# A change to a kernel

A Trainium2 kernel in raw Bass. Each change is traced through the code before it is run; then its result is given, and at the end why.

## The inputs

From the reference program:

~~~python
D_MODEL = 1024
BATCH = 1
SEQ = 256
DEPTH = 2
D_MIX = D_MODEL
D_POOL = D_MIX // 2
POOL_WINDOWS = (2, 4, 8, 16)
N_POOL_GROUPS = len(POOL_WINDOWS)
POOL_GROUP_DIM = D_POOL // N_POOL_GROUPS
D_ATTN = D_MIX - D_POOL
NA_HEAD_DIM = 32
NA_HEADS = D_ATTN // NA_HEAD_DIM
D_IN = D_POOL + 3 * D_ATTN
GRID_W = 64
NA_KH_MAX = 8
NA_KW = 16
D_FF = 4 * D_MODEL
N_EXPERTS = 8
TOP_K = 2
D_FF_EXPERT = (7 * D_MODEL) // 2
MOE_BLOCK = 256
RMS_EPS = 1e-6
N_DENSE = (DEPTH + 1) // 2
N_MOE = DEPTH // 2
kernel_name = 'hybrid_pool_natten_moe_encoder'
_drawn_inputs = setup_inputs
def setup_inputs(seed: int = 0) -> dict:
    key = jax.random.key(seed)
    ks = jax.random.split(key, 17)
    f32 = jnp.float32
    def nrm(k, shape, scale):
        return jax.random.normal(k, shape, f32) * scale
    def gain(k, shape):
        return 1.0 + 0.05 * jax.random.normal(k, shape, f32)
    return {
        'x': nrm(ks[0], (BATCH, SEQ, D_MODEL), 1.0),
        'mix_norm_pre': gain(ks[1], (DEPTH, D_MODEL)),
        'mix_norm_post': gain(ks[2], (DEPTH, D_MODEL)),
        'ffn_norm_pre': gain(ks[3], (DEPTH, D_MODEL)),
        'ffn_norm_post': gain(ks[4], (DEPTH, D_MODEL)),
        'w_in': nrm(ks[5], (DEPTH, D_MODEL, D_IN), D_MODEL ** -0.5),
        'pool_w': nrm(ks[6], (DEPTH, N_POOL_GROUPS, POOL_GROUP_DIM, POOL_GROUP_DIM), POOL_GROUP_DIM ** -0.5),
        'pool_scale': gain(ks[7], (DEPTH, D_POOL)),
        'na_rpb': nrm(ks[8], (DEPTH, NA_HEADS, 2 * NA_KH_MAX - 1, 2 * NA_KW - 1), 0.1),
        'w_out': nrm(ks[9], (DEPTH, D_MIX, D_MODEL), D_MIX ** -0.5),
        'dense_w_gate': nrm(ks[10], (N_DENSE, D_MODEL, D_FF), D_MODEL ** -0.5),
        'dense_w_up': nrm(ks[11], (N_DENSE, D_MODEL, D_FF), D_MODEL ** -0.5),
        'dense_w_down': nrm(ks[12], (N_DENSE, D_FF, D_MODEL), D_FF ** -0.5),
        'moe_router': nrm(ks[13], (N_MOE, D_MODEL, N_EXPERTS), D_MODEL ** -0.5),
        'moe_w_gate': nrm(ks[14], (N_MOE, N_EXPERTS, D_MODEL, D_FF_EXPERT), D_MODEL ** -0.5),
        'moe_w_up': nrm(ks[15], (N_MOE, N_EXPERTS, D_MODEL, D_FF_EXPERT), D_MODEL ** -0.5),
        'moe_w_down': nrm(ks[16], (N_MOE, N_EXPERTS, D_FF_EXPERT, D_MODEL), D_FF_EXPERT ** -0.5),
    }
def setup_inputs(seed=0):
    import zlib
    import numpy as np
    out = dict(_drawn_inputs(seed))
    spreads = {}
    factors = {}
    for name, (base, spread) in spreads.items():
        noise = np.random.default_rng([zlib.crc32(name.encode()), seed]).standard_normal(out[name].shape)
        drawn = base * np.exp(spread * noise) if base else spread * noise
        out[name] = __import__('jax').numpy.asarray(drawn.astype(out[name].dtype))
    for name, factor in factors.items():
        out[name] = (out[name] * factor).astype(out[name].dtype)
    return out
~~~

## The kernel

This version passes the check below. Parts that the changes do not touch are left out, as marked.

~~~python
from contextlib import ExitStack
import concourse.bass as bass
from concourse import mybir
from concourse.alu_op_type import AluOpType as ALU
ACT = mybir.ActivationFunctionType
AX = mybir.AxisListType
F32 = mybir.dt.float32
F32R = mybir.dt.float32r
I32 = mybir.dt.int32
P = 128
D = 1024
DT = D // P
S = 256
NT = S // P
DEPTH = 2
C4 = 512
C2 = 256
HEADS = 16
HD = 32
ROWS, COLS = 4, 64
QC = 32
WIN = 40
WIN0 = 24
KWIN = 16
RPB_H, RPB_R = 15 * 31, 31
# ... lines 26 to 31 left out
NE = 8
CAP = 96
PAIR = 64
ITEM_CAP = (CAP, PAIR, CAP, CAP, PAIR, CAP, CAP, PAIR)
ITEM_RANK = (0, 5, 1, 2, 6, 3, 4, 7)
EXTRA = 5
# ... lines 38 to 40 left out
DJ = D // 4
FT = FH // P
Q = 32
TG = CAP // Q
# ... lines 45 to 66 left out
K_ID, K_TRI, K_ONE = 0, P, 2 * P
# ... lines 68 to 70 left out
K_LT = K_EDGE + 64
# ... lines 72 to 81 left out
def hybrid_encoder(nc, x, mix_pre, mix_post, ffn_pre, ffn_post, w_in, pool_w, pool_scale, rpb,
                   w_out, d_gate, d_up, d_down, router, e_gate, e_up, e_down, consts, out):
    with ExitStack() as ctx:
        def sem(name):
            return ctx.enter_context(nc.semaphore(name))
# ... lines 87 to 109 left out
        pt23 = sb("pt23", [P, 2, D])
        h = sb("h", [P, NT, D])
        hs = sb("hs", [P, NT, D])
# ... lines 113 to 115 left out
        gpost = sb("gpost", [P, D])
# ... lines 117 to 120 left out
        st = sb("st", [P, 64])
# ... lines 122 to 126 left out
        sums = sb("sums", [P, 2, 4])
# ... lines 128 to 135 left out
        pt01 = sb("pt01", [P, 2, D], over="hs")
        assert 4 * RW <= 4 * 2 * D
        rwords = (sb("rwords_a", [P, RW], over="pt23"),
# ... lines 139 to 144 left out
        lgT = sb("lgT", [P, S], over="poolw", skip=4 * (DT * CAP + TG * DJ))
# ... lines 146 to 151 left out
        facc = sb("facc", [P, NT, D], over="prob")
        hid = sb("hid", [P, 2, TG, FJ], over="hT_hi")
        e = hid[:, :, :, :].rearrange("p h s (t r) -> p h s t r", r=Q)
        hidp = sb("hidp", [P, 2, FT, Q], over="hT_hi", skip=4 * 2 * TG * FJ)
        xT = sb("xT", [P, TG, DT, Q], over="poolw")
        y = sb("y", [P, TG, DJ], over="poolw", skip=4 * DT * CAP)
        pickw = sb("pickw", [P, NT, TG * P], over="poolw", skip=4 * (DT * CAP + TG * DJ))
        pick = sb("pick", [P, NT, CAP], over="poolw", skip=4 * (DT * CAP + TG * DJ + NT * TG * P))
        spread = sb("spread", [P, NT, TG, P], over="gpre")
        units = [sb(f"unit{k}", [P, UNIT], over="bias", skip=4 * UNIT * k) for k in range(SLOTS)]
        ident = cst[:, K_ID:K_ID + P]
# ... lines 163 to 172 left out
        before = cst[:, K_LT:K_LT + 64].rearrange("p (e f) -> p e f", e=NE)
# ... lines 174 to 182 left out
        def pt(k):
            t = pt01 if k < 2 else pt23
# ... lines 185 to 195 left out
                else:
                    out_.append((columns_half(src, c), hi.rearrange("p (t n) -> p t n", t=DT),
                                 lo.rearrange("p (t n) -> p t n", t=DT)))
            return out_
# ... lines 200 to 206 stand in the diff
        unit_done = sem("unit_done")
        hi_ready = sem("hi_ready")
        split_ready = sem("split_ready")
        half_done = sem("half_done")
# ... lines 211 to 215 left out
        gpost_landed = sem("gpost_landed")
# ... lines 217 to 221 left out
        squares = sem("squares")
# ... lines 223 to 247 left out
        rms_post = sem("rms_post")
        tile0_done = sem("tile0_done")
        h_ready = sem("h_ready")
# ... lines 251 to 275 left out
        spread_tp = sem("spread_tp")
        spread_ready = sem("spread_ready")
# ... lines 278 to 281 left out
        comb_done = sem("comb_done")
        facc_done = sem("facc_done")
# ... lines 284 to 286 left out
        def load_rwords(eng, layer, quarter):
            n = 4 * layer + quarter
            first = layer * HEADS * RPB_H + 4 * quarter * RPB_H + 7 * RPB_R + RPB_R // 2 - 8
            if layer:
                eng.wait_ge(bias_part, 2 * (n - 1))
            for r in range(ROWS):
                src = bass.AP(rpb.tensor, first - RPB_R * r - (QC - 1), [[1, QC], [1, RW]])
                eng.dma_start(word_buffer(layer, quarter)[QC * r:QC * (r + 1), :], src).then_inc(
                    rwords_landed[layer][quarter], 16)
        def window_delta(eng, link, layer, g, bufs):
            w = 2 << g
            src, n = uT[:, g, :], S + 2 * POOL_PAD
            for k in range(g + 1):
                n -= 1 << k
                dst = bufs[k % 2]
                link(eng.tensor_tensor(dst[:, 0:n], src[:, 0:n], src[:, (1 << k):(1 << k) + n], ALU.add))
# ... lines 303 to 305 left out
            link(eng.tensor_scalar(mean, mean, 1.0 / w, None, ALU.mult))
            ends = bass.AP(src, mean.offset, [list(mean.ap[0]), [S - 8, 2], [1, 8]])
            link(eng.tensor_tensor(ends, ends, edge[:, g], ALU.mult))
            return eng.tensor_tensor(delta[:, g, :], mean, uT[:, g, POOL_PAD:POOL_PAD + S], ALU.subtract)
        MH = 2 * MOE0
        def quad(j):
            return slice(Q * j, Q * (j + 1))
        def bank(half, s):
            return (pa, pb, pc)[s][:, half * C4:half * C4 + FJ]
# ... lines 315 to 328 left out
            return (i - NE) * EXTRA_TURNS + (-(-(NE * UNITS - slot) // SLOTS) + u // EXTRA_SLOTS + 1)
        def ends(i):
            return i * 2 - 6
# ... lines 332 to 339 stand in the diff
            sp.dma_start(h[:, :, :], x[0].rearrange("(t p) n -> p t n", p=P)).then_inc(x_landed, 16)
            sp.dma_start(cst[:, :], consts).then_inc(cst_landed, 16)
            def load(seq, src, tiles):
# ... lines 343 to 369 left out
            def load_unit(i, expert, u):
                part, v = u // DT, u % DT
                if part == 2:
# ... lines 373 to 375 left out
                else:
                    src = (e_gate, e_up)[part][0, expert].rearrange("e (t p) n -> p (e t) n", p=P)[:, v, :]
# ... lines 378 to 392 left out
            sp.wait_ge(rms_post, 2 * 3)
# ... lines 394 to 404 left out
            extra = sp.value_load(plan[0:1, 7:8], min_val=0, max_val=EXTRA)
            with sp.Fori(0, EXTRA) as n:
                with sp.If(n < extra):
# ... lines 408 to 411 left out
            for t in range(NT):
                sp.wait_ge(h_ready, 2 * 3 + t + 1)
# ... lines 414 to 416 left out
        def _(pool):
            steps = [0]
            def link(ins):
                steps[0] += 1
                ins.then_inc(pool_step, 1)
                pool.wait_ge(pool_step, steps[0])
# ... lines 423 to 427 left out
            def load_gpost(n):
                src = (mix_post if n % 2 == 0 else ffn_post)[n // 2]
                if n:
                    pool.wait_ge(h_ready, 2 * n)
                pool.dma_start(gpost[:, :], src.partition_broadcast(P)).then_inc(gpost_landed, 16)
            def build_bias(layer):
                for quarter in range(4):
                    pool.wait_ge(rwords_landed[layer][quarter], 64)
                    for b in range(2):
# ... lines 437 to 440 left out
                        first = 8 * (quarter // 2) + quarter % 2
                        pool.tensor_tensor(biasv[:, first:first + 7:2, b], words, m, ALU.add).then_inc(bias_part, 1)
# ... lines 443 to 557 left out
            pool.memset(facc[:, :, :].rearrange("p t n -> p (t n)"), 0.0).then_inc(facc_done, 1)
            plan_items()
        @block.tensor
        def _(pe):
            mm = pe.matmul
# ... lines 563 to 569 left out
            def transposes(n):
                for t in range(NT):
                    pe.wait_ge(hs_ready, 2 * n + t + 1)
                    bank = (pc, pd)[t]
# ... lines 574 to 579 left out
            def mixing(layer):
# ... lines 581 to 615 left out
                def turn(g):
# ... lines 617 to 662 left out
                if layer == 0:
                    pe.wait_ge(rows_landed, 16)
                    pe.transpose(pb[:, 0:8], rows[:, :], ident[0:8, 0:8]).then_inc(cols_tp, 1)
# ... lines 666 to 689 left out
                for g in range(4):
                    ins = mm(pc[:, g * S:(g + 1) * S], poolw[:, g, :], delta[:, g, :], start=True, stop=True)
# ... lines 692 to 696 left out
            def dense():
                h0 = 2 * MIX_LOADS
                for j, (what, b) in enumerate(DENSE):
                    for c in range(2):
                        parts = split_half(h0 + 2 * j + c)
                        if what == "down":
                            parts = [w.rearrange("p (t n) -> p t n", t=2) for w in parts]
                            pe.wait_ge(dhid_ready, 2 * b + c + 1)
                            for t in range(NT):
                                for f in range(2):
                                    still = [a[:, 2 * c + f, t * P:(t + 1) * P] for a in (dhid_hi, dhid_lo)]
                                    for n in range(2):
                                        ins = product((pa, pb)[t][:, n * C4:(n + 1) * C4], still,
# ... lines 710 to 714 left out
                        else:
# ... lines 716 to 718 left out
                            bank = (pc if what == "gate" else pd)[:, c * C4:(c + 1) * C4]
                            for f in range(2):
                                for dt in range(DT):
                                    if (j, c, f, dt) == (0, 0, 0, 4):
                                        pe.wait_ge(hT_ready, 4 * 2)
                                    ins = product(bank[:, f * S:(f + 1) * S], [w[:, dt, f * P:(f + 1) * P] for w in parts],
                                                  (hT_hi[:, dt, :], hT_lo[:, dt, :]), dt == 0, dt == DT - 1)
                        ins.then_inc(half_done, 1)
            def routing():
                pe.wait_ge(router_landed, 16)
                pe.wait_ge(hT_hi_ready, 4 * 3 + 2)
                for half in range(2):
                    if half:
                        pe.wait_ge(hT_ready, 4 * 3 + 2)
                    for j in range(4):
                        dt = 4 * half + j
                        ins = mm(pb[quad(j), 0:S], router_sb[:, dt, :], hT_full[:, dt, :], start=half == 0, stop=half == 1)
                ins.then_inc(logits_done, 1)
                pe.wait_ge(lgT_ready, 1)
                for t in range(NT):
                    ins = mm(pa[:, t * NE:(t + 1) * NE], lgT[:, t * P:(t + 1) * P], quad_sum, start=True, stop=True)
# ... lines 740 to 742 left out
                mm(pa[:, C4:C4 + 1], tri, sel0[:, 0:1], start=True, stop=True)
                mm(pa[:, C4 + 1:C4 + 2], ones, sel0[:, 0:1], start=True, stop=False)
                mm(pa[:, C4 + 1:C4 + 2], tri, sel0[:, 1:2], start=False, stop=True).then_inc(count0_done, 1)
# ... lines 746 to 748 left out
                mm(pb[:, C4:C4 + NE], tri, sel[:, 0], start=True, stop=True)
                mm(pb[:, C4 + NE:C4 + 2 * NE], ones, sel[:, 0], start=True, stop=False)
                mm(pb[:, C4 + NE:C4 + 2 * NE], tri, sel[:, 1], start=False, stop=True)
                mm(pb[:, C4 + 2 * NE:C4 + 3 * NE], ones, sel[:, 0], start=True, stop=False)
                mm(pb[:, C4 + 2 * NE:C4 + 3 * NE], ones, sel[:, 1], start=False, stop=True).then_inc(count_done, 1)
            def gather(i, groups):
                pe.wait_ge(pick_ready, i + 1)
                for s in range(groups):
                    for t in range(NT):
                        for j in range(4):
                            blocks = hs[:, t, :].rearrange("p (b j a) -> p b j a", j=4, a=Q)[:, :, j, :]
# ... lines 760 to 789 stand in the diff
                def landed(u):
                    pe.wait_ge(unit_landed[unit_slot(i, u)], unit_loads(i, u) * 16)
                def project_tokens(dt, u, half, s):
                    w = units[unit_slot(i, u)]
                    for j in range(4):
                        at = half * FH + j * FJ
                        ins = mm(bank(half, s)[quad(j)], xT[:, s, dt, :], w[:, at:at + FJ],
                                 start=dt == 0, stop=dt == DT - 1)
                    return ins
                def project_hidden(half, u, tiles, s):
                    for t in tiles:
                        for j in range(4):
                            at = t * D + j * DJ
                            w = units[unit_slot(i, u + at // UNIT)][:, at % UNIT:at % UNIT + DJ]
                            ins = mm(down_out[s][quad(j)], e[:, half, s, t, :], w, start=half == t == 0 and s != 2,
                                     stop=half == 1 and t == FT - 1, skip_group_check=s == 2)
                    return ins
                if not first:
                    pe.wait_ge(facc_done, ends(i) if extra else i)
                if extra:
                    gather(i, groups)
                pe.wait_ge(x_ready, i + 1)
                for dt in range(DT):
                    landed(dt)
                    for half in range(2):
                        for s in range(groups):
                            if first and dt == 0 and (half, s) == (1, 1):
                                pe.wait_ge(slots_ready, 1)
                            ins = project_tokens(dt, dt, half, s)
# ... lines 819 to 824 stand in the diff
                    for half in range(2):
                        for s in range(groups):
                            if dt == 0:
# ... lines 828 to 832 left out
                if not first:
                    pe.wait_ge(y_act, i)
                for v in range(0, DT, 2):
# ... lines 836 to 838 left out
                    landed(u)
                    for s in range(groups):
                        if v % HALF_UNITS == 0:
# ... lines 842 to 850 stand in the diff
                    ins.then_inc(unit_done, 1)
                    if v == HALF_UNITS and not (last or extra):
                        pe.wait_ge(spread_ready, i + 1)
                        gather(i + 1, after)
# ... lines 855 to 857 left out
                if last or extra:
# ... lines 859 to 868 left out
            for i in range(NE):
                g = [ITEM_CAP[n] // Q for n in (max(i - 1, 0), i)] + [ITEM_CAP[i + 1] // Q if i + 1 < NE else TG]
                expert_item(i, g[1], g[0], g[2], first=i == 0, last=i == NE - 1)
            extra = pe.value_load(plan[0:1, 7:8], min_val=0, max_val=EXTRA)
            with pe.Fori(0, EXTRA) as n:
                with pe.If(n < extra):
                    expert_item(n + NE, TG, TG, TG, extra=True)
        @block.scalar
        def _(act):
            counts = {"split": 0, "squares": 0}
            def split_to(n):
                while counts["split"] < n:
# ... lines 881 to 884 left out
                    elif c == 0 or k == 1:
# ... lines 886 to 889 left out
                    act.activation(hi, src, ACT.Copy).then_inc(hi_ready, 1)
                    counts["split"] += 1
            def rms(dst, src, c):
                counts["squares"] += 1
                s = st[:, c:c + 1]
                act.activation(dst, src, ACT.Square, accum_out=s).then_inc(squares, 1)
                act.wait_ge(squares, counts["squares"])
                return act.activation(s, s, ACT.Sqrt, scale=1.0 / D, bias=cst[:, K_EPS:K_EPS + 1])
            def pre_norm(n):
                for t in range(NT):
                    if n == 0:
                        act.wait_ge(x_landed, 16)
                    else:
                        act.wait_ge(h_ready, 2 * (n - 1) + t + 1)
                    rms(hs[:, t, :], h[:, t, :], 2 * n + t).then_inc(rms_pre, 1)
                for t in range(NT):
                    if n == 3:
                        act.wait_ge(hs_tp, 4 * n + 2 * t + 1)
                        act.activation(hT_full[:, 0:4, t * P:(t + 1) * P],
                                       (pc, pd)[t][:, 0:C4].rearrange("p (a n) -> p a n", a=4),
                                       ACT.Copy).then_inc(hT_hi_ready, 1)
                        continue
                    for k in range(2):
                        act.wait_ge(hs_tp, 4 * n + 2 * t + k + 1)
                        act.activation(hT_hi[:, 4 * k:4 * k + 4, t * P:(t + 1) * P],
                                       (pc, pd)[t][:, k * C4:(k + 1) * C4].rearrange("p (a n) -> p a n", a=4),
                                       ACT.Copy).then_inc(hT_hi_ready, 1)
            def post_norm(n, value):
# ... lines 918 to 932 stand in the diff
                    act.wait_ge(half_done, h0 + 1)
                    for m in range(2):
                        dst = qT[:, m, :].rearrange("p (b r c) -> p r b c", b=2, r=ROWS)
                        ins = act.activation(dst, query_order(pc[:, m * S:(m + 1) * S]), ACT.Copy, scale=HD ** -0.5)
                    ins.then_inc(fill_act, 1)
                def fill(f, dst):
                    act.wait_ge(half_done, h0 + f + 1)
                    act.activation(dst, pc[:, 0:C4].rearrange("p (a n) -> p a n", a=2), ACT.Copy).then_inc(fill_act, 1)
# ... lines 941 to 948 left out
                def probs_out(g):
# ... lines 950 to 952 left out
                    act.activation(pt(g % 4)[:, 1], pb[:, C4:2 * C4].rearrange("p (m q) -> p m q", m=4),
                                   ACT.Copy).then_inc(pt_act, 1)
# ... lines 955 to 971 left out
                for b in range(2):
                    act.wait_ge(pv_done, GROUPS * layer + 4 * (b + 1))
                    dst = yaT_hi[:, :, :].rearrange("p e (r c) -> p (e r) c", r=ROWS)[:, :, QC * b:QC * (b + 1)]
                    act.activation(dst, token_order(pd[:, b * C4:(b + 1) * C4]), ACT.Copy).then_inc(yaT_hi_ready, 1)
# ... lines 976 to 979 left out
                for g in range(4):
                    c = 4 * layer + g
                    ins = act.activation(ypT_hi[:, g, :], pc[:, g * S:(g + 1) * S], ACT.Copy, scale=cols[:, c:c + 1])
                ins.then_inc(ypT_hi_ready, 1)
                split_to(h0 + 14 if layer == 0 else h0 + 12)
            def dense():
                h0 = 2 * MIX_LOADS
                for j, (what, b) in enumerate(DENSE):
                    for c in range(2):
                        k = h0 + 2 * j + c
                        split_to(k + 3)
                        if what == "gate":
# ... lines 992 to 994 left out
                            act.activation(dsilu[:, c, :], pc[:, c * C4:(c + 1) * C4], ACT.Silu).then_inc(
                                dsilu_ready, 1)
                        elif what == "up":
                            act.wait_ge(dprod_ready, 2 * b + c + 1)
# ... lines 999 to 1005 stand in the diff
                            act.wait_ge(unit_done, i * UNITS + DT)
                        else:
# ... lines 1008 to 1018 stand in the diff
                if groups == TG:
                    ins = act.activation(y[:, 2, :], down_out[2], ACT.Copy)
                ins.then_inc(y_act, 1)
# ... lines 1022 to 1025 left out
            post_norm(0, 2 * MIX_LOADS)
# ... lines 1027 to 1029 left out
            post_norm(1, 2 * (MIX_LOADS + DENSE_LOADS))
            pre_norm(2)
            mixing(1)
            post_norm(2, MH)
            pre_norm(3)
            act.wait_ge(lshift_ready, 1)
# ... lines 1036 to 1042 stand in the diff
                with act.If(n < extra):
                    expert_item(n + NE, TG, extra=True)
            post_norm(3, extra * 2 + NE)
        @block.vector
        def _(dve):
            counts = {"step": 0, "split": 0}
            def link(ins):
                counts["step"] += 1
                ins.then_inc(dve_step, 1)
                dve.wait_ge(dve_step, counts["step"])
# ... lines 1053 to 1059 left out
            def rms_inverse(c):
                link(dve.reciprocal(st[:, c:c + 1], st[:, c:c + 1]))
            def pre_norm(n):
                dve.wait_ge(gpre_landed, 16 * (n + 1))
                for t in range(NT):
                    dve.wait_ge(rms_pre, 2 * n + t + 1)
                    rms_inverse(2 * n + t)
                    dve.scalar_tensor_tensor(out=hs[:, t, :], in0=h[:, t, :], scalar=st[:, 2 * n + t:2 * n + t + 1],
                                             in1=gpre[:, :], op0=ALU.mult, op1=ALU.mult).then_inc(hs_ready, 1)
                for t in range(NT):
                    if n == 3:
                        dve.wait_ge(hs_tp, 4 * n + 2 * t + 2)
                        dve.tensor_copy(hT_full[:, 4:8, t * P:(t + 1) * P],
                                        (pc, pd)[t][:, C4:2 * C4].rearrange("p (a n) -> p a n", a=4)).then_inc(
                            hT_ready, 1)
                        continue
                    for k in range(2):
                        dve.wait_ge(hT_hi_ready, 4 * n + 2 * t + k + 1)
                        part = (slice(None), slice(4 * k, 4 * k + 4), slice(t * P, (t + 1) * P))
                        dve.tensor_tensor(hT_lo[part],
                                          (pc, pd)[t][:, k * C4:(k + 1) * C4].rearrange("p (a n) -> p a n", a=4),
                                          hT_hi[part].bitcast(F32), ALU.subtract).then_inc(hT_ready, 1)
            def post_norm(n, value):
# ... lines 1083 to 1097 stand in the diff
                                             in1=h[:, t, :], op0=ALU.mult, op1=ALU.add).then_inc(h_ready, 1)
            def mixing(layer):
                h0 = 2 * mixing_first_load(layer)
                def fill_q():
                    dve.wait_ge(half_done, h0 + 2)
                    for m in range(2, 4):
                        dst = qT[:, m, :].rearrange("p (b r c) -> p r b c", b=2, r=ROWS)
                        ins = dve.tensor_scalar(dst, query_order(pc[:, m * S:(m + 1) * S]), HD ** -0.5, None, ALU.mult)
                    ins.then_inc(fill_dve, 1)
                def fill(f, dst):
                    dve.wait_ge(half_done, h0 + f + 1)
                    dve.tensor_copy(dst, pc[:, C4:2 * C4].rearrange("p (a n) -> p a n", a=2)).then_inc(fill_dve, 1)
                def add_bias(g):
# ... lines 1111 to 1120 left out
                    sc = pa[:, :].rearrange("p (m n) -> p m n", m=4)[:, :, 0:ROWS * WIN].rearrange(
                        "p m (i j) -> p m i j", i=ROWS)
                    bs = bias[:, :].rearrange("p (k m b i j) -> p k m b i j", k=4, m=4, b=2, i=ROWS)[:, g % 4, :, b]
                    dve.tensor_tensor(win, sc, bs, ALU.add).then_inc(scored, 1)
# ... lines 1125 to 1127 left out
                    dve.tensor_scalar(nm, nm, -1.0, None, ALU.mult).then_inc(negmax_ready, 1)
                def normalise(g):
# ... lines 1130 to 1133 left out
                    for m in range(4):
                        ins = dve.tensor_scalar(win[:, m], win[:, m], r[:, m:m + 1], None, ALU.mult)
                    ins.then_inc(prob_ready, 1)
                def probs_out(g):
# ... lines 1138 to 1140 left out
                    dve.tensor_copy(pt(g % 4)[:, 0], pb[:, 0:C4].rearrange("p (m q) -> p m q", m=4)).then_inc(
                        pt_dve, 1)
                split_to(h0 + 3)
                if layer == 0:
                    dve.wait_ge(cols_tp, 1)
                    dve.tensor_copy(cols[:, :], pb[:, 0:8]).then_inc(cols_ready, 1)
# ... lines 1147 to 1161 left out
                for b in range(2):
# ... lines 1163 to 1165 left out
                    dve.tensor_tensor(cut[0], token_order(pd[:, b * C4:(b + 1) * C4]), cut[1].bitcast(F32),
# ... lines 1167 to 1179 left out
            def dense():
                h0 = 2 * MIX_LOADS
                for j, (what, b) in enumerate(DENSE):
                    for c in range(2):
                        k = h0 + 2 * j + c
                        split_to(k + 3)
                        if what == "up":
# ... lines 1187 to 1189 left out
                            dve.tensor_tensor(buf, buf, pd[:, c * C4:(c + 1) * C4], ALU.mult).then_inc(dprod_ready, 1)
# ... lines 1191 to 1194 left out
            def routing():
# ... lines 1196 to 1206 left out
                dve.tensor_copy(lgT[:, :], pb[:, 0:S]).then_inc(lgT_ready, 1)
                dve.wait_ge(logits_tp, 1)
                link(dve.tensor_copy(lg, pa[:, 0:16]))
                above, rank0, sel0, cnt0 = f(240, 16), f(68, 2), f(70, 2), f(72, 2)
                link(dve.tensor_tensor(te(above), te(lg), te(lg)[:, :, 0:1].broadcast_to([P, NT, NE]), ALU.is_gt))
                link(dve.tensor_reduce(rank0, te(above), AX.X, ALU.add))
# ... lines 1213 to 1215 left out
                lower = before.unsqueeze(1).broadcast_to([P, NT, NE, NE])
                dve.tensor_tensor(big, other, own, ALU.is_gt)
                link(dve.tensor_tensor(big2, other, own, ALU.is_equal))
                for t in range(NT):
                    ins = dve.tensor_tensor(big2[:, t], big2[:, t], before, ALU.mult)
# ... lines 1221 to 1223 left out
                dve.tensor_copy(cnt0, pa[:, C4:C4 + 2]).then_inc(cur_ready, 1)
                dve.wait_ge(cur_ready, 1)
                for t in range(NT):
                    ins = dve.tensor_scalar(pick[:, t, :], iota[:, 0:CAP], cnt0[:, t:t + 1], sel0[:, t:t + 1],
                                            ALU.is_equal, ALU.mult)
                ins.then_inc(pick_ready, 1)
                link(dve.tensor_tensor(f(256, 128), f(256, 128), f(384, 128), ALU.add))
                dve.tensor_reduce(te(rank), big, AX.X, ALU.add)
# ... lines 1232 to 1237 left out
                link(dve.tensor_tensor(ex, ex, sel, ALU.mult))
                link(dve.tensor_reduce(den, te(ex), AX.X, ALU.add))
                link(dve.reciprocal(den, den))
                link(dve.tensor_tensor(te(gates), te(ex), den.unsqueeze(2).broadcast_to([P, NT, NE]), ALU.mult))
                tokens_in(0, TG)
                dve.wait_ge(count_done, 1)
                link(dve.scalar_tensor_tensor(out=pos, in0=pb[:, C4:C4 + 16], scalar=1.0, in1=sel,
                                              op0=ALU.add, op1=ALU.mult))
                link(dve.tensor_scalar(pos, pos, -1.0, None, ALU.add))
                dve.tensor_copy(item_pos[:, :, 0:1], te(pos)[:, :, 0:1])
                dve.tensor_copy(cnt, pb[:, C4 + 16:C4 + 24])
                dve.tensor_copy(item_gate[:, :, 0:1], te(gates)[:, :, 0:1]).then_inc(slots_ready, 1)
            def make_pick(i, groups):
                n = Q * groups
                for t in range(NT):
                    ins = dve.tensor_scalar(pick[:, t, 0:n], iota[:, 0:n], cur[:, 2, t:t + 1], None, ALU.is_equal)
                ins.then_inc(pick_ready, 1)
            def make_picks(i, groups):
                at, nxt = [slice(n, n + 1) if isinstance(n, int) else bass.ds(n, 1) for n in (i, i + 1)]
                dve.tensor_copy(cur[:, 0, :], item_pos[:, :, at].rearrange("p t i -> p (t i)"))
                dve.tensor_copy(cur[:, 1, :], item_gate[:, :, at].rearrange("p t i -> p (t i)"))
                dve.tensor_copy(cur[:, 2, :], item_pos[:, :, nxt].rearrange("p t i -> p (t i)")).then_inc(cur_ready, 1)
                dve.wait_ge(cur_ready, i + 2)
                slot = iota[:, 0:Q * groups].rearrange("p (s r) -> p s r", s=groups).unsqueeze(2).broadcast_to(
                    [P, groups, 4, Q])
                for t in range(NT):
                    ins = dve.tensor_scalar(pickw[:, t, 0:groups * P].rearrange("p (s j r) -> p s j r", j=4, r=Q), slot,
                                            cur[:, 0, t:t + 1], cur[:, 1, t:t + 1], ALU.is_equal, ALU.mult)
                ins.then_inc(pickw_ready, 1)
            def tokens_in(i, groups):
                dve.wait_ge(gather_done, i + 1)
# ... lines 1269 to 1289 stand in the diff
                n = ready_count(i, half, s, groups)
                dve.wait_ge(silu_done, n)
                if order >= 2:
# ... lines 1293 to 1297 left out
                dve.tensor_tensor(buf.rearrange("p t r -> p r t"),
                                  hid[:, half, s, :].rearrange("p (r t) -> p r t", t=FT),
                                  bank(half, s).rearrange("p (r t) -> p r t", t=FT), ALU.mult).then_inc(
# ... lines 1301 to 1304 left out
            def expert_item(i, groups, after, first=False, last=False, extra=False):
                if extra:
                    combined_end(i - 1)
                    make_pick(i, groups)
                    tokens_in(i, groups)
                if not first:
                    dve.wait_ge(spread_tp, i)
# ... lines 1312 to 1327 stand in the diff
            pre_norm(1)
            dense()
            post_norm(1, 2 * (MIX_LOADS + DENSE_LOADS))
            pre_norm(2)
            mixing(1)
            post_norm(2, MH)
            pre_norm(3)
            routing()
            for i in range(NE):
                if i == NE - 1:
                    dve.wait_ge(plan_ready, 1)
                expert_item(i, ITEM_CAP[i] // Q, ITEM_CAP[i + 1] // Q if i + 1 < NE else TG, first=i == 0,
                            last=i == NE - 1)
            extra = dve.value_load(plan[0:1, 7:8], min_val=0, max_val=EXTRA)
# ... lines 1342 to 1348 stand in the diff
        'moe_w_down']
def shape_constants():
    import numpy as np
    c = np.zeros((P, K_ALL), np.float32)
# ... lines 1353 to 1357 left out
    for b in range(2):
        first = np.clip(QC - 1 - p % QC + QC * b - KWIN // 2, 0, COLS - KWIN)[:, None]
        col = WIN0 * b + np.arange(WIN)[None, :]
        seen = (col >= first) & (col < first + KWIN)
# ... lines 1362 to 1369 left out
    c[:, K_SUM:K_SUM + NE] = (p % Q)[:, None] == e[None, :]
# ... lines 1371 to 1374 left out
    c[:, K_CAP:K_CAP + NE] = ITEM_CAP
# ... lines 1376 to 1394 left out
~~~

## The check

Each version is built for the chip and then run in the instruction-level simulator with its race detector on. The run must end, and the outputs must be finite and agree with the reference within bounds. A version can fail by a data race, a semaphore race, a deadlock, NaN or inf, wrong values, a read of memory that it has not written, or a refusal by the build. The simulator fills memory that was never written with NaN and refuses most reads of bytes that still belong to an earlier tile.

## Change 1, to the kernel above

~~~diff
--- before.py
+++ after.py
@@ -200,7 +200,8 @@
         def rows_first(seq):
             j = seq % (MIX_LOADS + DENSE_LOADS)
             return 4 <= j < MIX_LOADS or (j >= MIX_LOADS and DENSE[j - MIX_LOADS][0] == "down")
-        pa, pb, pc, pd = (ctx.enter_context(nc.psum_tensor(n, [P, 2 * C4], F32)) for n in ("pa", "pb", "pc", "pd"))
+        psum = ctx.enter_context(nc.psum_tensor("psum", [P, 8 * C4], F32))
+        pa, pb, pc, pd = (psum[:, 2 * C4 * n:2 * C4 * (n + 1)] for n in range(4))
         half_landed = sem("half_landed")
         w_landed = [sem(f"w_landed{i}") for i in range(RING)]
         unit_landed = [sem(f"unit_landed{i}") for i in range(SLOTS)]
@@ -332,8 +333,12 @@
         gather_out = (pa[:, 0:DJ], pa[:, C4:C4 + DJ], pa[:, DJ:2 * DJ])
         down_out = (pd[:, 0:DJ], pd[:, C4:C4 + DJ], pd[:, DJ:2 * DJ])
         comb_out = (pb[:, 0:C4], pb[:, C4:2 * C4], pc[:, 0:C4], pc[:, C4:2 * C4])
-        end_out = (tuple(b[:, 0:DJ] for b in comb_out),
-                   (pa[:, 0:DJ], pa[:, C4:C4 + DJ], pd[:, 0:DJ], pd[:, C4:C4 + DJ]))
+        last_out = (pc[:, 0:C4], pc[:, C4:2 * C4], pd[:, 0:C4], pd[:, C4:2 * C4])
+        end_out = ((pa[:, 0:DJ], pa[:, C4:C4 + DJ], pb[:, 0:DJ], pb[:, C4:C4 + DJ]),
+                   (pc[:, 0:DJ], pc[:, C4:C4 + DJ], pd[:, 0:DJ], pd[:, C4:C4 + DJ]))
+        def by_bank(ap):
+            return ap.rearrange("p (b n) -> p b n", b=4)
+        total = [psum[:, 4 * C4 * t:4 * C4 * (t + 1)].rearrange("p (b n) -> p b n", b=4)[:, :, 0:DJ] for t in range(NT)]
         block = ctx.enter_context(nc.Block())
         @block.sync
         def _(sp):
@@ -760,30 +765,39 @@
                             ins = mm(gather_out[s][quad(j)], pick[:, t, Q * s:Q * (s + 1)], blocks,
                                      start=t == 0, stop=t == NT - 1)
                 ins.then_inc(gather_done, 1)
-            def combine(i, groups):
+            def combine(i, groups, outs):
                 pe.wait_ge(y_act, i + 1)
                 pe.wait_ge(spread_ready, i + 1)
                 for t in range(NT):
                     for s in range(groups):
                         for j in range(4):
-                            ins = mm(comb_out[j][:, t * DJ:(t + 1) * DJ], spread[quad(j), t, s, :], y[quad(j), s, :],
+                            ins = mm(outs[j][:, t * DJ:(t + 1) * DJ], spread[quad(j), t, s, :], y[quad(j), s, :],
                                      start=s == 0, stop=s == groups - 1)
                 ins.then_inc(comb_done, 1)
             def combine_end(i, groups):
                 pe.wait_ge(y_act, i + 1)
                 pe.wait_ge(spread_ready, i + 1)
-                pe.wait_ge(facc_done, ends(i))
-                for t in range(NT):
+                for t in range(NT):
+                    if t:
+                        for j in range(2, 4):
+                            mm(end_out[t][j], ident, facc[:, t, j * DJ:(j + 1) * DJ], start=True, stop=False,
+                               skip_group_check=True)
                     for s in range(groups):
                         for j in range(4):
                             ins = mm(end_out[t][j], spread[quad(j), t, s, :], y[quad(j), s, :],
-                                     start=s == 0, stop=s == groups - 1)
+                                     start=False, stop=s == groups - 1, skip_group_check=True)
                     ins.then_inc(comb_done, 1)
-            def turn_picks(i, groups):
+            def sum_so_far(i):
+                pe.wait_ge(facc_done, ends(i))
+                for t in range(NT):
+                    for j in range(4 - 2 * t):
+                        mm(end_out[t][j], ident, facc[:, t, j * DJ:(j + 1) * DJ], start=True, stop=False,
+                           skip_group_check=True)
+            def turn_picks(i, groups, bank):
                 pe.wait_ge(pickw_ready, i + 1)
                 for t in range(NT):
                     for s in range(groups):
-                        ins = pe.transpose(pa[:, t * C4 + s * P:t * C4 + (s + 1) * P], pickw[:, t, s * P:(s + 1) * P],
+                        ins = pe.transpose(bank[:, t * C4 + s * P:t * C4 + (s + 1) * P], pickw[:, t, s * P:(s + 1) * P],
                                            ident)
                 ins.then_inc(spread_tp, 1)
             def expert_item(i, groups, before, after, first=False, last=False, extra=False):
@@ -819,6 +833,11 @@
                             if dt == DT - 1 and (half, s) != (1, groups - 1):
                                 ins.then_inc(gate_done, count_step(half, s, groups))
                     ins.then_inc(unit_done, 1)
+                    if last and dt == 1:
+                        combine(i - 1, before, last_out)
+                    if last and dt == 3:
+                        pe.wait_ge(facc_done, i + 1)
+                        turn_picks(i, groups, pc)
                 for dt in range(DT):
                     u = DT + dt
                     landed(u)
@@ -842,9 +861,13 @@
                             pe.wait_ge(e_ready, ready_count(i, half, s, groups))
                         project_hidden(half, h0, range(row, row + 3), s)
                     if v == HALF_UNITS:
-                        if not (first or extra):
-                            combine(i - 1, before)
-                        turn_picks(i, groups)
+                        if not (first or last or extra):
+                            combine(i - 1, before, comb_out)
+                        if not last:
+                            turn_picks(i, groups, pa)
+                        if last or extra:
+                            pe.wait_ge(spread_ready, i + 1)
+                            sum_so_far(i)
                     landed(u + 1)
                     for s in range(groups):
                         ins = project_hidden(half, h0, range(row + 3, row + 4), s)
@@ -918,15 +941,15 @@
                 act.preload_act_table(ACT.Sqrt)
                 for t in range(NT):
                     if n == 3:
-                        act.wait_ge(facc_done, value + t + 1)
+                        act.wait_ge(comb_done, value + t)
                     elif t == 0:
                         act.wait_ge(tile0_done, n + 1)
                     else:
                         act.wait_ge(half_done, value)
                     if n == 1:
                         act.wait_ge(bias_part, 8 * DEPTH)
-                    src = facc[:, t, :] if n == 3 else (pa, pb)[t][:, :]
-                    rms(pt23[:, t, :], src, 8 + 2 * n + t).then_inc(rms_post, 1)
+                    src = total[t] if n == 3 else (pa, pb)[t][:, :]
+                    rms(by_bank(pt23[:, t, :]) if n == 3 else pt23[:, t, :], src, 8 + 2 * n + t).then_inc(rms_post, 1)
             def mixing(layer):
                 h0 = 2 * mixing_first_load(layer)
                 def fill_q():
@@ -999,7 +1022,15 @@
                             act.activation(dhid_hi[:, 2 * c:2 * c + 2, :],
                                            dsilu[:, c, :].rearrange("p (f n) -> p f n", f=2), ACT.Copy).then_inc(
                                 dhid_hi_ready, 1)
-            def expert_item(i, groups, first=False, extra=False):
+            def spread_in(i, groups, bank, combined_before):
+                act.wait_ge(spread_tp, i + 1)
+                if combined_before is not None:
+                    act.wait_ge(comb_done, combined_before)
+                act.activation(spread[:, :, 0:groups, :], bank[:, :].rearrange("p (t s n) -> p t s n", t=NT, n=P)[
+                    :, :, 0:groups, :], ACT.Copy).then_inc(spread_ready, 1)
+            def expert_item(i, groups, first=False, last=False, extra=False):
+                if last:
+                    spread_in(i, groups, pc, i)
                 for half in range(2):
                     for s in range(groups):
                         if (half, s) == (1, groups - 1):
@@ -1008,11 +1039,8 @@
                             act.wait_ge(gate_done, i * PARTS + bank_count(half, s, groups))
                         act.activation(hid[:, half, s, :], bank(half, s), ACT.Silu).then_inc(
                             silu_done, bank_step(s, groups))
-                act.wait_ge(spread_tp, i + 1)
-                if not first:
-                    act.wait_ge(comb_done, ends(i) - 1 if extra else i)
-                act.activation(spread[:, :, 0:groups, :], pa[:, :].rearrange("p (t s n) -> p t s n", t=NT, n=P)[
-                    :, :, 0:groups, :], ACT.Copy).then_inc(spread_ready, 1)
+                if not last:
+                    spread_in(i, groups, pa, None if first else ends(i) - 1 if extra else i)
                 act.wait_ge(unit_done, i * UNITS + UNITS)
                 both = pd[:, :].rearrange("p (b n) -> p b n", b=2)[:, :, 0:DJ]
                 ins = act.activation(y[:, 0:2, :], both, ACT.Copy)
@@ -1036,7 +1064,7 @@
             act.activation(rt[:, 48:64], rt[:, 32:48], ACT.Exp).then_inc(lexp_done, 1)
             act.preload_act_table(ACT.Silu)
             for i in range(NE):
-                expert_item(i, ITEM_CAP[i] // Q, first=i == 0)
+                expert_item(i, ITEM_CAP[i] // Q, first=i == 0, last=i == NE - 1)
             act.wait_ge(plan_ready, 1)
             extra = act.value_load(plan[0:1, 7:8], min_val=0, max_val=EXTRA)
             with act.Fori(0, EXTRA) as n:
@@ -1083,15 +1111,17 @@
                 dve.wait_ge(gpost_landed, 16 * (n + 1))
                 for t in range(NT):
                     if n == 3:
-                        dve.wait_ge(facc_done, value + t + 1)
+                        dve.wait_ge(comb_done, value + t)
                     elif t == 0:
                         dve.wait_ge(tile0_done, n + 1)
                     else:
                         dve.wait_ge(half_done, value)
-                    if n < 3:
-                        dve.wait_ge(squares, 4 * n + 3 + t)
-                    src = facc[:, t, :] if n == 3 else (pa, pb)[t][:, :]
-                    link(dve.tensor_tensor(hs[:, t, :], src, gpost[:, :], ALU.mult))
+                    dve.wait_ge(squares, 4 * n + 3 + t)
+                    if n == 3:
+                        scaled = dve.tensor_tensor(by_bank(hs[:, t, :]), total[t], by_bank(gpost[:, :]), ALU.mult)
+                    else:
+                        scaled = dve.tensor_tensor(hs[:, t, :], (pa, pb)[t][:, :], gpost[:, :], ALU.mult)
+                    link(scaled)
                     dve.wait_ge(rms_post, 2 * n + t + 1)
                     rms_inverse(8 + 2 * n + t)
                     dve.scalar_tensor_tensor(out=h[:, t, :], in0=hs[:, t, :], scalar=st[:, 8 + 2 * n + t:9 + 2 * n + t],
@@ -1269,21 +1299,17 @@
                 for s in range(groups):
                     ins = dve.transpose(xT[:, s, :, :].rearrange("p t r -> p (t r)"), gather_out[s])
                 ins.then_inc(x_ready, 1)
-            def combined(i):
+            def combined(i, outs):
                 dve.wait_ge(comb_done, i + 1)
                 dve.wait_ge(facc_done, i + 1)
                 for j in range(4):
                     part = facc[:, :, j * DJ:(j + 1) * DJ]
-                    ins = dve.tensor_tensor(part, part, comb_out[j].rearrange("p (t n) -> p t n", t=NT), ALU.add)
+                    ins = dve.tensor_tensor(part, part, outs[j].rearrange("p (t n) -> p t n", t=NT), ALU.add)
                 ins.then_inc(facc_done, 1)
             def combined_end(i):
                 for t in range(NT):
                     dve.wait_ge(comb_done, ends(i) + t)
-                    dve.wait_ge(facc_done, ends(i) + t)
-                    for j in range(4):
-                        part = facc[:, t, j * DJ:(j + 1) * DJ]
-                        ins = dve.tensor_tensor(part, part, end_out[t][j], ALU.add)
-                    ins.then_inc(facc_done, 1)
+                    dve.tensor_copy(by_bank(facc[:, t, :]), total[t]).then_inc(facc_done, 1)
             def hidden(i, half, s, groups):
                 order = half * groups + s
                 buf = hidp[:, order % 2]
@@ -1312,16 +1338,21 @@
                     dve.wait_ge(e_ready, i * BANKS)
                 dve.wait_ge(gather_done, i + 1)
                 dve.wait_ge(items_ready, 2)
+                if last:
+                    make_picks(i, groups)
+                    combined(i - 1, last_out)
                 for half in range(2):
                     for s in range(groups):
                         hidden(i, half, s, groups)
+                if last:
+                    return
                 make_picks(i, groups)
-                if not (last or extra):
-                    make_pick(i + 1, after)
-                if not (first or extra):
-                    combined(i - 1)
-                if not (last or extra):
-                    tokens_in(i + 1, after)
+                if extra:
+                    return
+                make_pick(i + 1, after)
+                if not first:
+                    combined(i - 1, comb_out)
+                tokens_in(i + 1, after)
             pre_norm(0)
             mixing(0)
             post_norm(0, 2 * MIX_LOADS)
@@ -1342,7 +1373,6 @@
             with dve.Fori(0, EXTRA) as n:
                 with dve.If(n < extra):
                     expert_item(n + NE, TG, TG, extra=True)
-            combined_end(extra + (NE - 1))
             post_norm(3, extra * 2 + NE)
 _INS = ['x', 'mix_norm_pre', 'mix_norm_post', 'ffn_norm_pre', 'ffn_norm_post', 'w_in', 'pool_w', 'pool_scale',
         'na_rpb', 'w_out', 'dense_w_gate', 'dense_w_up', 'dense_w_down', 'moe_router', 'moe_w_gate', 'moe_w_up',
~~~

### Trace

**Step 1. Hunks in order.**
- PSUM: one tensor `psum` [128, 4096] F32 replaces four; `pa..pd` become 1024-column slices (banks 0-1, 2-3, 4-5, 6-7).
- `last_out` = banks 4-7; `end_out[0]` = banks 0-3 and `end_out[1]` = banks 4-7, 256 columns each; `total[t]` views the same.
- PE: `combine` takes `outs`; `combine_end` accumulates on seeds of `facc`; `sum_so_far` is new; `turn_picks` takes a bank.
- PE last item: `combine(6)` after dt 1, `turn_picks(7)` into `pc` after dt 3; seeds at `v == HALF_UNITS`.
- ACT: `post_norm` 3 reads `total[t]` on `comb_done`; `spread_in` goes first in the last item.
- DVE: `post_norm` 3 reads PSUM after `squares`; `combined_end` copies; the last item does `make_picks` and `combined(6)` before `hidden`; the final `combined_end` is gone.

**Step 2. Space and views.** 4096 × 4 = 16384 bytes per partition, all eight banks, the same total as 4 × 4096. `total[1]` = `psum[:, 2048:4096]` as 4 × 512, columns 0:256: starts 2048, 2560, 3072, 3584, which are `pc` 0, `pc` 512, `pd` 0, `pd` 512. These are `end_out[1]`. `total[0]` matches `end_out[0]` likewise. `by_bank` cuts 1024 into 4 × 256, so shapes agree with `total[t]`. Each matmul output stays in one bank. Every printed use of `pa..pd` slices them; uses on left-out lines cannot be judged.

**Step 3. Do the semaphore counts fit?** `facc_done`: memset 1, `combined(k)` gives k+2, so `combined(6)` gives 8. `comb_done`: `combine(k)` gives k+1, so 7 after `combine(6)`, then `combine_end(7)` gives 8 and 9. `ends(7)` = 8, `ends(8)` = 10.
- `combined(6)` waits `comb_done` 7 and `facc_done` 7: both reached.
- PE at dt 3 waits `facc_done, i + 1` = 8: reached by `combined(6, last_out)`.
- `sum_so_far(7)` waits 8: met.
- Extra 8: `combined_end(7)` waits `comb_done` 8, 9, then raises `facc_done` to 9, 10. PE at the top of item 8 waits `ends(8)` = 10. A middle extra, 10: `ends(10)` = 14 = 10 + 2·2.
- `post_norm(3, extra * 2 + NE)`: with extra 0 it waits `comb_done` 8 and 9; with extra 5 it waits 18 and 19, and the total is 9 + 10 = 19. Every count agrees.

**Step 4. Can the last item deadlock?** PE in item 7 passes `facc_done` 7 (`combined(5)`) and `x_ready` 8, which DVE's item 6 gives through `tokens_in(7)`. After dt 1, `combine(6)` waits `y_act` 7 and `spread_ready` 7, both from ACT's item 6, whose needs (`unit_done` 7·UNITS) PE has already issued. DVE item 7 waits `spread_tp` 7 and `gather_done` 8, both from PE's item 6, does `make_picks(7)`, then waits `comb_done` 7. PE at dt 3 waits `facc_done` 8 and `pickw_ready` 8: DVE supplies both before any `hidden`. ACT waits `spread_tp` 8 before its first Silu; PE reaches that transpose without needing a Silu, since gate products do not wait on `silu_done`. The chain runs forward and ends.

**Step 5. Does `combine(6)` in banks 4-7 collide with anything?** `ITEM_CAP[7]` = 64, so `groups` = 2, and `bank(half, s)` touches only `pa` and `pb`. The open gate groups there are not disturbed by `first_mm` in other banks. `pc` last held `comb_out` of item 5, read by `combined(5)`, covered by `facc_done` 7. `pd` held item 6's `down_out`, read by ACT, covered by `y_act` 7. Next writers: `turn_picks(7, pc)` and later item 7's `down_out` in `pd`, both after the PE wait for `facc_done` 8. `spread_in(7)` reads `pc` after `spread_tp` 8, and DVE's read of `pc` ended before that. No two engines share a bank.

**Step 6. SBUF reuse moved forward.** `make_picks(7)` overwrites `pickw`; `turn_picks(6)` read it, closed by `dve.wait_ge(spread_tp, i)` = 7. `cur` is overwritten after `make_pick(7)` read it in item 6, with `combined(5)`, `tokens_in(7)` and semaphore waits between. The copy of `item_pos[8]` into `cur[:, 2]` comes after `plan_ready` and `items_ready`. `spread` is overwritten by `spread_in(7)` after `comb_done` 7, which is `combine(6)`, its last reader. `y` is rewritten after `unit_done` 64-style counts of item 7's end, later in PE order than `combine(6)`.

**Step 7. Are the seeds safe?** At `v == HALF_UNITS` the preceding `s` loop has waited `e_ready` for half 1 of every group, which follows DVE's read of each `bank(half, s)` in `pa`, `pb`, `pc`. The `tensor_copy` or transpose producing `e_ready` is partly left out, but it depends on the product. In an extra item, `turn_picks` has put data in `pa`, read by ACT; `pe.wait_ge(spread_ready, i + 1)` orders the seed after it. In the last item the same wait covers `pc`. That wait cannot block: in an extra, ACT needs `comb_done` `ends(i) - 1` = 9 for item 8, already there, and `spread_tp` just issued; DVE's `make_picks` follows `hidden`.
`sum_so_far` fills banks 0-3 (t = 0) and 4, 5 (t = 1). Until `combine_end`, PE writes only `down_out` in banks 6 and 7. The seeds of 6 and 7 follow `y_act` i+1. All eight are seeded once: 4 + 2 + 2.

**Step 8. `has_written`.** The PSUM page of the Trainium skill says that `first_mm` clears the bank over the written quadrants and that later matmuls without it add where the bit is set. Each seed covers 128 partitions × 256 columns with `start=True`; the K = 32 products that follow with `start=False` write the same 128 × 256, so they add. The seed goes through the PE, as that page demands for a nonzero seed. Value: `ident` transposed times `facc`, i.e. `facc` itself in fp32. Row tile j writes only bank j of its half, so two row tiles never share a bank. `down_out[2]` still relies on group 0's start clearing its bank's bits: PE order there is unchanged, and the seeds leave that bank before the next item's start.

**Step 9. `facc` against the PE reads.** Seeds of `facc[:, 1]` for j = 2, 3 are issued before t = 1's products, whose end gives `comb_done` 9; `combined_end` writes `facc[:, 1]` only after that. `facc[:, 0]` is read in `sum_so_far`, before `comb_done` 8. The copy replaces rather than adds, correct because the old sum is inside PSUM. No doubled term.

**Step 10. `post_norm(3)`.** ACT reads banks 0-3 after `comb_done` 8 while PE works on 4-7. DVE waits for `squares`: pre-norms 0-3 give 8, post-norms 0-2 give 6, so the first square is 15 = 4·3+3, and the second 16. Thus DVE reads each half after ACT has read it, and ACT on half 1 meets DVE on half 0 only. DVE has one PSUM input; `gpost` is in SBUF. Could `accum_out` with a [128, 4, 256] source sum only the inner dimension? The destination is [128, 1], and the skill says the engine adds results along the free dim into one accumulator; the total is the sum over 1024 elements. `hs` is overwritten after `comb_done`, later than every gather.

**Step 11. Weighing.** No count, bank or value disagrees. The riskiest new access is the seed into `pa`/`pb`/`pc` in the middle of the down projection, closed by the `e_ready` waits and `pe.wait_ge(spread_ready, i + 1)`; next is the PSUM read shared by ACT and DVE, closed by `dve.wait_ge(squares, 4 * n + 3 + t)`. The remaining doubt lies in left-out lines that may use `pa..pd` as tensors, and in the multi-bank accumulating read. The forecast is a pass.

Verdict before the run: it passes the check (chance of passing: 84 in 100).

### Result

The version passed the check. It also gave the right result on a Trainium2 chip.

## Why change 1 passed

A near version failed with a data race:

~~~text
PsumBankConflict: PSUM bank conflict (core 0): PE WRITE(pb) and the earlier PE WRITE(pb) both use PSUM bank 2, partitions 0-31, and nothing orders them: the earlier instruction is PE instruction #8703 and engine PE is only synchronized with PE instructions through #8697. PSUM collision: two Tensor Engine matmuls from different row tiles (stationary operands at SBUF partitions 32 and 0, tiling mode 32x128) write the same PSUM bank quadrant (partitions 0-127 and 0-127) without ordering. The PE array runs different row tiles of one tiling mode concurrently; on trn2 this is NRT error 1004 (PSUM_COLLISION) at 4 or more fp32 columns per matmul and silently wrong sums at 1-2 columns.
[cut]
~~~

From that version to this one (the hunks that bear on the fault; 6 others are left out):

~~~diff
--- before.py
+++ after.py
@@ -201,5 +201,6 @@
             j = seq % (MIX_LOADS + DENSE_LOADS)
             return 4 <= j < MIX_LOADS or (j >= MIX_LOADS and DENSE[j - MIX_LOADS][0] == "down")
-        pa, pb, pc, pd = (ctx.enter_context(nc.psum_tensor(n, [P, 2 * C4], F32)) for n in ("pa", "pb", "pc", "pd"))
+        psum = ctx.enter_context(nc.psum_tensor("psum", [P, 8 * C4], F32))
+        pa, pb, pc, pd = (psum[:, 2 * C4 * n:2 * C4 * (n + 1)] for n in range(4))
         half_landed = sem("half_landed")
         w_landed = [sem(f"w_landed{i}") for i in range(RING)]
@@ -334,5 +335,9 @@
         comb_out = (pb[:, 0:C4], pb[:, C4:2 * C4], pc[:, 0:C4], pc[:, C4:2 * C4])
         last_out = (pc[:, 0:C4], pc[:, C4:2 * C4], pd[:, 0:C4], pd[:, C4:2 * C4])
-        total = (pc, pb)
+        end_out = ((pa[:, 0:DJ], pa[:, C4:C4 + DJ], pb[:, 0:DJ], pb[:, C4:C4 + DJ]),
+                   (pc[:, 0:DJ], pc[:, C4:C4 + DJ], pd[:, 0:DJ], pd[:, C4:C4 + DJ]))
+        def by_bank(ap):
+            return ap.rearrange("p (b n) -> p b n", b=4)
+        total = [psum[:, 4 * C4 * t:4 * C4 * (t + 1)].rearrange("p (b n) -> p b n", b=4)[:, :, 0:DJ] for t in range(NT)]
         block = ctx.enter_context(nc.Block())
         @block.sync
@@ -773,17 +778,20 @@
                 pe.wait_ge(y_act, i + 1)
                 pe.wait_ge(spread_ready, i + 1)
-                for turn in range(2):
+                for t in range(NT):
+                    if t:
+                        for j in range(2, 4):
+                            mm(end_out[t][j], ident, facc[:, t, j * DJ:(j + 1) * DJ], start=True, stop=False,
+                               skip_group_check=True)
                     for s in range(groups):
                         for j in range(4):
-                            t = (turn + j) % 2
-                            ins = mm(total[t][:, j * DJ:(j + 1) * DJ], spread[quad(j), t, s, :], y[quad(j), s, :],
-                                     start=False, stop=turn == 1 and s == groups - 1, skip_group_check=True)
-                ins.then_inc(comb_done, 2)
+                            ins = mm(end_out[t][j], spread[quad(j), t, s, :], y[quad(j), s, :],
+                                     start=False, stop=s == groups - 1, skip_group_check=True)
+                    ins.then_inc(comb_done, 1)
             def sum_so_far(i):
                 pe.wait_ge(facc_done, ends(i))
                 for t in range(NT):
-                    for j in range(2):
-                        mm(total[t][:, j * C4:(j + 1) * C4], ident, facc[:, t, j * C4:(j + 1) * C4],
-                           start=True, stop=False, skip_group_check=True)
+                    for j in range(4 - 2 * t):
+                        mm(end_out[t][j], ident, facc[:, t, j * DJ:(j + 1) * DJ], start=True, stop=False,
+                           skip_group_check=True)
             def turn_picks(i, groups, bank):
                 pe.wait_ge(pickw_ready, i + 1)
~~~

The easiest place to break is `combine_end`. Its K = 32 products take `spread[quad(j), t, s, :]` from SBUF partition 32j, so each j is a different row tile. With nothing between them, different row tiles of one tiling mode may not write one PSUM bank and quadrant at once. The message and the PSUM skill page both state that rule.

The near version wrote `total[t][:, j * DJ:(j + 1) * DJ]` with `total = (pc, pb)`. DJ is 256 and a bank holds 512 fp32, so j = 0 and 1 share one bank and j = 2 and 3 the next. The message names bank 2, which is the first bank of `pb`, with stationary operands at partitions 32 and 0: likely the products of j = 1 and j = 0 for t = 1. Alternating t by `(turn + j) % 2` did not order them.

This version writes `mm(end_out[t][j], ...)`. The entries of `end_out` begin at columns 0 and C4 of `pa`, `pb`, `pc` and `pd`. Row tile j therefore has bank j for t = 0 and bank 4 + j for t = 1. The single `psum` tensor lets `total[t]` read the four separated 256-column pieces as one operand. The partial sum survives because each bank is first seeded through `ident` with `start=True`, and the products then use `start=False`.

The trace in hindsight. The forecast was right. Step 8 decided it: "Row tile j writes only bank j of its half, so two row tiles never share a bank." Step 11 then ranked the seed timing and the shared read as riskiest, although the row-tile layout is what the near version got wrong; the ground was still covered.

Step 6 is false in "`unit_done` 64-style counts": ACT waits for `i * UNITS + UNITS`, 8·UNITS for item 7. Since `part == 2` occurs with `u // DT` and DT is 8, UNITS exceeds 16 and the count exceeds 128. The ordering it supports stands.

The pass settles the doubts about left-out uses of `pa` to `pd` and about the multi-bank `accum_out` read. Step 7 rested partly on the left-out producer of `e_ready`.

To carry over. When an accumulation is re-laid in PSUM and its matmuls take stationary operands from different 32-partition row tiles, list the bank of every row tile's output. Two row tiles of one tiling mode with no ordering between them need different banks or quadrants, even when their columns are disjoint.
